# A change to a kernel

A Trainium2 kernel in Tile. Each change is traced through the code before it is run; then its result is given, and at the end why.

## The inputs

From the reference program:

~~~python
D_MODEL = 1024
BATCH = 1
SEQ = 256
DEPTH = 1
GRID_W = 64
CTX_LEN = 256
GLA_HEADS = 4
GLA_DK = 64
GLA_DV = 128
GLA_WIDTH = GLA_HEADS * GLA_DV
GATE_RANK = 16
GATE_NORMALIZER = 16.0
CHUNK = 64
POOL_WINDOWS = (2, 4, 8, 16)
POOL_GROUP = 128
POOL_WIDTH = POOL_GROUP * len(POOL_WINDOWS)
MIX_WIDTH = GLA_WIDTH + POOL_WIDTH
Q_COLS = GLA_HEADS * GLA_DK
K_COLS = GLA_HEADS * GLA_DK
V_COLS = GLA_WIDTH
G_COLS = GLA_WIDTH
A_COLS = 2 * GATE_RANK
P_COLS = POOL_WIDTH
OFF_K = Q_COLS
OFF_V = OFF_K + K_COLS
OFF_G = OFF_V + V_COLS
OFF_A = OFF_G + G_COLS
OFF_P = OFF_A + A_COLS
IN_COLS = OFF_P + P_COLS
N_GROUPS = 4
EXPERTS_PER_GROUP = 8
N_EXPERTS = N_GROUPS * EXPERTS_PER_GROUP
TOP_K_INNER = 2
D_EXPERT = 256
EPS = 1e-6
Q_BLOCK = 128
ROPE_THETA = 10000.0
GN_EPS = 1e-5
NEG_BIG = -1e30
A_HEADS = 8
A_HEAD_DIM = 64
IDX_HEADS = 8
IDX_DIM = 64
TOPK_MAX = 256
A_WIDTH = A_HEADS * A_HEAD_DIM
R_HEADS = 4
R_QK_DIM = 128
R_V_DIM = 256
R_WIDTH = R_HEADS * R_V_DIM
D_FF = 2816
def setup_inputs(seed=0):
    out = dict(first_inputs(seed))
    for name, value in second_inputs(seed + 1).items():
        if name != "x":
            out[name + "_2"] = value
    return out
def setup_inputs(seed=0):
    import zlib
    import numpy as np
    out = dict(_drawn_inputs(seed))
    spreads = {}
    factors = {'gla_norm_g': 2.784,
     'pool_scale': 3.337,
     'ffn1_norm_2': 4.737,
     'mix_norm_2': 2.789,
     'ret_gn_2': 6.997,
     'ffn2_norm_2': 5.49,
     'ple_norm_2': 8.0}
    for name, (base, spread) in spreads.items():
        noise = np.random.default_rng([zlib.crc32(name.encode()), seed]).standard_normal(out[name].shape)
        drawn = base * np.exp(spread * noise) if base else spread * noise
        out[name] = __import__('jax').numpy.asarray(drawn.astype(out[name].dtype))
    for name, factor in factors.items():
        out[name] = (out[name] * factor).astype(out[name].dtype)
    return out
~~~

## The kernel

This version passes the check below. Parts that the changes do not touch are left out, as marked.

~~~python
from contextlib import ExitStack, contextmanager
import numpy as np
import concourse.bass as bass
import concourse.tile as tile
from concourse import mybir
from concourse._compat import with_exitstack
F32 = mybir.dt.float32
F32R = mybir.dt.float32r
I32 = mybir.dt.int32
BF16 = mybir.dt.bfloat16
AF = mybir.ActivationFunctionType
ALU = mybir.AluOpType
AX = mybir.AxisListType
PSUM = bass.MemoryType.PSUM
P = 128
D = 1024
KD = 8
NE = 32
NU = 11
CAP = 32
NEG = -1e30
GONE = -3e38
TWO_PI_A = 6.28125
TWO_PI_B = float(np.float32(2 * np.pi - 6.28125))
TWO_PI_C = float(2 * np.pi - 6.28125 - float(np.float32(2 * np.pi - 6.28125)))
PI_SAFE = 3.1415925
def shape_constants():
# ... lines 28 to 30 left out
    blocks = [
# ... lines 32 to 34 left out
        np.concatenate([k // 64 == m[:, 0:32], k // 64 == m[:, 0:32] - 2, np.tile(np.arange(1, 33)[None, :], (P, 1)),
# ... lines 36 to 42 left out
    ]
    cst = np.stack(blocks, 1).astype(np.float32).reshape(P, -1)
    def window(n, w):
        lo = w // 2
        hi = w - 1 - lo
        i = np.arange(n)
        a, b = np.clip(i - lo, 0, n), np.clip(i + hi + 1, 0, n)
        mat = (i[None, :] >= a[:, None]) & (i[None, :] < b[:, None])
        return mat / (b - a)[:, None]
# ... lines 52 to 71 left out
def body(ctx: ExitStack, tc: tile.TileContext, I, out, dbg=None):
    nc = tc.nc
    mm = nc.tensor.matmul
    V, S, G = nc.vector, nc.scalar, nc.gpsimd
    cp = ctx.enter_context(tc.tile_pool(name="cp", bufs=1))
    xp = ctx.enter_context(tc.tile_pool(name="xp", bufs=1))
    gp4 = ctx.enter_context(tc.tile_pool(name="gp4", bufs=10))
    gp2 = ctx.enter_context(tc.tile_pool(name="gp2", bufs=7))
    gp1 = ctx.enter_context(tc.tile_pool(name="gp1", bufs=6))
    sp = ctx.enter_context(tc.tile_pool(name="sp", bufs=2))
    psa = ctx.enter_context(tc.tile_pool(name="psa", bufs=4, space=PSUM))
    psb = ctx.enter_context(tc.tile_pool(name="psb", bufs=4, space=PSUM))
    ends = {"left": ctx.enter_context(ExitStack()), "right": ctx.enter_context(ExitStack())}
    kinds, turn_of = {}, {}
    SHAPES = {"g4": ([P, 1024], F32), "raw": ([P, 2048], F32), "hi": ([P, 1024], F32R), "lo": ([P, 1024], F32R), "mw": ([P, 3, 2 * D], F32)}
    def weight_pools(side, *pools):
        ends[side].close()
        for kind in SHAPES:
            kinds[kind] = [x for x in kinds.get(kind, []) if x[0] != side]
            turn_of[kind] = 0
        for kind, bufs in pools:
            name = f"{kind}{side[0]}{sum(x[0] == side for x in kinds[kind])}"
            pool = ends[side].enter_context(tc.tile_pool(name=name, bufs=bufs, side=side, reuse_waits="tile"))
            kinds[kind] += [(side, pool)] * bufs
    def weight(kind, name=None, dt=None):
        of = kinds[kind]
        pool = of[turn_of[kind] % len(of)][1]
        turn_of[kind] += 1
        shape, dt0 = SHAPES[kind]
        return pool.tile(shape, dt or dt0, tag=kind, name=name or kind)
    def t4x(name, dt=F32):
        return weight("g4", name, dt)
    weight_pools("left", ("raw", 3), ("hi", 4), ("lo", 4), ("g4", 4))
    weight_pools("right", ("raw", 2), ("hi", 2), ("lo", 2))
    def acc():
        return psa.tile([P, 512], F32, tag="acc", name="acc")
    def bank():
        return psb.tile([P, 512], F32, tag="mm", name="mm")
    def small(n, name, bufs=2, dt=F32):
        return sp.tile([P, n], dt, tag=name, name=name, bufs=bufs)
    def t4(name, dt=F32):
        return gp4.tile([P, 1024], dt, tag="g4", name=name)
    def t2(name, dt=F32):
        return gp2.tile([P, 512], dt, tag="g2", name=name)
    def t1(name, dt=F32):
        return gp1.tile([P, 256], dt, tag="g1", name=name)
    def blocks(name, n, dt=F32, x=0):
        tiles = [(t4x if i < x else t4)(f"{name}{i}", dt).rearrange("p (a b) -> p a b", b=256) for i in range((n + 3) // 4)]
        return [tiles[k // 4][:, k % 4, :] for k in range(n)], tiles
    def blocks2(name, n, x=0):
        tiles = [(t4x if i < x else t4)(f"{name}{i}", F32R).rearrange("p (a i b) -> p a i b", a=2, i=2) for i in range(n // 2)]
        return [tiles[k // 2][:, k % 2] for k in range(n)]
    def show(name, ap):
        if dbg is not None and name in dbg:
            nc.sync.dma_start(dbg[name], ap)
    def v2(ap):
        return ap.rearrange("p (a b) -> p a b", a=2)
    def v4(ap):
        return ap.rearrange("p (a b) -> p a b", a=4)
    def load(src, a, b):
        t = weight("raw")
        v = t[:, : a * b].rearrange("p (a b) -> p a b", a=a)
        asked[:] = [nc.sync.dma_start(v, src)]
        return v
    asked = []
    behind = []
    @contextmanager
    def after(instructions):
        with ExitStack() as order:
            for i in instructions:
                order.enter_context(tc.issue_after(i.ins))
            yield
    def split(raw):
        a, b = raw.shape[1], raw.shape[2]
        hi = weight("hi")
        lo = weight("lo")
        h = hi[:, : a * b].rearrange("p (a b) -> p a b", a=a)
        l = lo[:, : a * b].rearrange("p (a b) -> p a b", a=a)
        with after(behind):
            split_act(h, l, raw)
        return h, l
    def kxn(w, k0, nk, c0, n):
        return load(w[k0 * P:(k0 + nk) * P, c0:c0 + n].rearrange("(k p) f -> p k f", p=P), nk, n)
    def split_act(hi, lo, src):
        S.copy(hi, src)
        return V.tensor_tensor(lo, src, hi.bitcast(F32), op=ALU.subtract)
    newton = []
    def rsqrt(ss, n, scale, eps, name, ss2=None):
# ... lines 160 to 185 left out
    def rms(xt):
        ss = small(2, "rmsss", 4)
        junk = gp2.tile([P, 1024], BF16, tag="g2", name="junk")
        for i in range(2):
            c = slice(i * 512, (i + 1) * 512)
            S.activation(junk[:, c], xt[:, c], AF.Square, accum_out=ss[:, i:i + 1])
        return rsqrt(ss[:, 0:1], 1, 1.0 / D, 1e-6, "rms", ss[:, 1:2])
    def row_bcast(dst, row, n):
        nc.sync.dma_start(dst, bass.AP(tensor=row.tensor, offset=row.offset, ap=[[0, P], [1, n]]))
        return dst
    cst = cp.tile([P, 4, P], F32, name="cst")
    ident, ones = cst[:, 0, :], cst[:, 1, :]
    iota, pow4, mine = cst[:, 3, 64:96], cst[:, 3, 96:107], cst[:, 3, 112:120]
    tri = t4("tri", F32R)[:, 0:640]
    LF, LB, SF, SB, AFW = (tri[:, i * P:(i + 1) * P] for i in range(5))
    csil = small(16, "csil", 1).rearrange("p (v k) -> p v k", v=2)
    for v, name in enumerate((I["c"][0], I["c_ctx"])):
        nc.scalar.dma_start(csil[:, v, :], name.rearrange("(p k) -> p k", k=KD))
    vrow = t1("vrow")[:20, :P]
    nc.scalar.dma_start(cst, I["cst"][:, 0:512].rearrange("p (a b) -> p a b", b=P))
    nc.scalar.dma_start(vrow[0:8, :], I["norm1_g"][0].rearrange("(k p) -> k p", p=P))
    nc.scalar.dma_start(vrow[8:12, :], I["pool_scale"][0].rearrange("(k p) -> k p", p=P))
    nc.scalar.dma_start(vrow[12:20, :], I["ret_gn_2"][0].rearrange("(k p) -> k p", p=P))
    b12 = t2("b12")[:12, :]
    nc.scalar.dma_start(b12, I["b_ada"][0].rearrange("(j n) -> j n", n=512))
    g2T = cp.tile([P, KD], F32, name="g2T")
    nc.scalar.dma_start(g2T.rearrange("p (b k) -> p b k", k=4), I["norm2_g"][0].rearrange("(b p k) -> p b k", p=P, k=4))
    xres = xp.tile([P, 2, D], F32, name="xres")
    xT2 = xp.tile([P, KD, 2, 256], F32R, name="xT2")
    xTh, xTl = xT2[:, :, 0, :], xT2[:, :, 1, :]
    cstr = cp.tile([P, 3, P], F32R, name="cstr")
    identr, onesr, strictr = (cstr[:, i, :] for i in range(3))
    CI = cp.tile([P, 2, 32], F32R, name="CI")
    vT = cp.tile([P, 20], F32, name="vT")
    sT = cp.tile([P, KD, 32], F32, name="sT")
    G.memset(sT, 0.0)
    S.activation(sT[:, :, 0:2], csil.rearrange("p v k -> p k v"), AF.Silu)
    ps = bank()
    nc.tensor.transpose(ps[:, :20], vrow, ident[:20, :20])
    V.tensor_copy(vT, ps[:, :20])
    V.tensor_copy(cstr, cst[:, 0:3, :])
    V.tensor_copy(CI, v2(cst[:, 3, 0:64]))
    g1T = vT[:, 0:8]
    pscT = vT[:, 8:12]
    rgnT = vT[:, 12:20]
    def tok_mm(pa, lhs, raw, n, starts, stops, kh, skip=(0, 0), k2s=(0, 1)):
        for k2 in k2s:
            hi, lo = split(raw[:, 2 * k2:2 * k2 + 2, :])
            for s, (h_, l_) in enumerate(lhs):
                for t in range(2):
                    c = slice(t * P, (t + 1) * P)
                    for kk in range(2):
                        k = 4 * kh + 2 * k2 + kk
                        o, z = pa[s][t][:, skip[s]:n], slice(skip[s], n)
                        mm(o, h_[k][:, c], hi[:, kk, z], start=k == starts, stop=False)
                        mm(o, l_[k][:, c], hi[:, kk, z], start=False, stop=False)
                        mm(o, h_[k][:, c], lo[:, kk, z], start=False, stop=k == stops)
    def tok_panel(lhs, w, c0, n, skip=(0, 0), between=None):
        pa = [(acc(), acc()) for _ in lhs]
        for kh in range(2):
            tok_mm(pa, lhs, kxn(w, 4 * kh, 4, c0, n), n, 0, KD - 1, kh, skip)
            if between:
                between()
        return pa
    def col_block(raw, x2, nk):
        hi, lo = split(raw)
        pb = bank()
        for k in range(nk):
            mm(pb, hi[:, k, :], x2[k], start=k == 0, stop=False, skip_group_check=True)
        for k in range(nk):
            mm(pb[:, 0:256], lo[:, k, :], x2[k][:, 0:256], start=False, stop=k == nk - 1, skip_group_check=True)
        return pb
    def halves(dst, pb):
        S.copy(dst, pb[:, 256:512])
        V.tensor_tensor(dst, dst, pb[:, 0:256], op=ALU.add)
    def down(w, nk, hh, hl, order=None, between=None):
        pa = [[acc() for _ in range(2)] for _ in range(2)]
        order = order or list(range(0, nk, 2))
        seq = [k + kk for k in order for kk in range(2)]
        def step(k, t, hi, lo, ns=(0, 1)):
            c = slice(t * P, (t + 1) * P)
            for n in ns:
                mm(pa[t][n], hh[k][:, c], hi[:, 0, n * 512:(n + 1) * 512], start=k == seq[0], stop=False)
            for n in ns:
                mm(pa[t][n], hl[k][:, c], hi[:, 0, n * 512:(n + 1) * 512], start=False, stop=False)
            for n in ns:
                mm(pa[t][n], hh[k][:, c], lo[:, 0, n * 512:(n + 1) * 512], start=False, stop=k == seq[-1])
        late = []
        for k0 in order:
            if between and k0 == order[len(order) // 2]:
                between()
            raw = kxn(w, k0, 2, 0, D)
            for kk in range(2):
                parts = split(raw[:, kk:kk + 1, :])
                step(k0 + kk, 0, *parts)
                if k0 + kk in seq[-4:]:
                    late.append((k0 + kk, parts))
                else:
                    step(k0 + kk, 1, *parts)
        for n in range(2):
            for k, parts in late:
                step(k, 1, *parts, ns=(n,))
        return pa
    def ffn_pair(wg, wu, c0, hh, hl, k0):
        rg, ru = kxn(wg, 0, 8, c0[0], 256), kxn(wu, 0, 8, c0[1], 256)
        for m in range(2):
            sg, su = t1("ffsg"), t1("ffsu")
            for dst, raw in ((sg, rg), (su, ru)):
                halves(dst, col_block(raw[:, :, m * P:(m + 1) * P], xT2_, KD))
            S.activation(sg, sg, AF.Silu)
            V.tensor_tensor(sg, sg, su, op=ALU.mult)
            split_act(hh[k0 + m], hl[k0 + m], sg)
    xTh_ = [xTh[:, k, :] for k in range(KD)]
    xTl_ = [xTl[:, k, :] for k in range(KD)]
    xT2_ = [xT2[:, k].rearrange("p i c -> p (i c)") for k in range(KD)]
    w_in = I["w_in"][0]
    w_ada = I["w_ada"][0].rearrange("(p k) f -> p k f", k=KD)
    def ada_half(b, k2):
        w = weight("raw").rearrange("p (j k f) -> p j k f", j=2, k=2)
        for j in range(2):
            nc.sync.dma_start(w[:, j], w_ada[:, 2 * k2:2 * k2 + 2, D * j + 512 * b:D * j + 512 * b + 512])
        return w
    halves_a = [ada_half(0, 0)]
    cin = [t4x("cin"), t4x("cin")]
    for t in range(2):
        nc.sync.dma_start(cin[t], I["ctx"][0, t * P:(t + 1) * P, :])
    halves_a.append(ada_half(0, 1))
    for t in range(2):
        nc.sync.dma_start(xres[:, t, :], I["x"][0, t * P:(t + 1) * P, :])
    halves_a += [ada_half(0, 2), ada_half(0, 3)]
    first = kxn(w_in, 0, 4, 0, 512)
    msel = small(4, "msel", 1).rearrange("p (j v) -> p j v", j=2)
    pairs = ident.rearrange("p (e j v) -> p e j v", e=2, j=2)[:, :, :, 0:2]
    V.tensor_tensor(msel, pairs[:, 0], pairs[:, 1], op=ALU.add)
    def ada_part(pa, w, k2):
        for kk in range(2):
            for j in range(2):
                i = 2 * kk + j
                mm(pa[32 * i:32 * i + 32, :], sT[:, 2 * k2 + kk, :], w[:, j, kk, :], start=k2 == 0,
                   stop=k2 == 3 and kk == 1, skip_group_check=True)
    gaT = [cp.tile([P, 4, 2], F32, name=f"gaT{b}") for b in range(2)]
    modT = [cp.tile([P, 4, 2, 2], F32, name=f"modT{b}") for b in range(2)]
    def ada_end(pa, b):
        for j in range(2):
            sel = ident[:12, 2 * j + b:2 * j + b + 1].to_broadcast([12, 32])
            mm(pa[32 * j:32 * j + 32, :], sel, b12, start=False, stop=True, skip_group_check=True)
        row = t2("modrow")
        S.copy(row, pa)
        pt = bank()
        for s in range(4):
            mm(pt[:, 4 * s:4 * s + 4], row[:, s * P:(s + 1) * P], msel.rearrange("p j v -> p (j v)"), start=True, stop=True)
        V.tensor_copy(modT[b], pt[:, 0:16].rearrange("p (s j v) -> p s j v", s=4, j=2))
        V.scalar_tensor_tensor(gaT[b], modT[b][:, :, 1, :], 1.0, g1T[:, 4 * b:4 * b + 4, None].to_broadcast([P, 4, 2]),
                               op0=ALU.add, op1=ALU.mult)
    def ada_wide(j):
        part = t4x("ada")
        G.memset(part, 0.0)
        nc.sync.dma_start(part[0:1, :], I["b_ada"][0:1, j * D:(j + 1) * D])
        return part
    def ada_step(part, j, k2):
        w = load(w_ada[:, 2 * k2:2 * k2 + 2, j * D:(j + 1) * D], 2, D)
        for kk in range(2):
            V.scalar_tensor_tensor(part, w[:, kk, :], sT[:, 2 * k2 + kk, 0:1], part, op0=ALU.mult, op1=ALU.add)
    def spread(part, add=None, mul=None):
        for n in range(2):
            c = slice(n * 512, (n + 1) * 512)
            pb = bank()
            mm(pb, ones, part[:, c], start=True, stop=True)
            if mul is None:
                S.copy(part[:, c], pb)
            else:
                V.scalar_tensor_tensor(part[:, c], pb, add, mul[:, c], op0=ALU.add, op1=ALU.mult)
    wa = t1("wa").rearrange("p (k f) -> p k f", f=32)
    wd = t2("wd")[:65, :]
    V.memset(wd, 0.0)
    def norm_T(src, name):
        xn = [t4("xn"), t4("xn")]
        dst, tiles = blocks(name, KD)
        rr = [rms(src[t]) for t in range(2)]
        for t in range(2):
            S.activation(xn[t], src[t], AF.Copy, scale=rr[t])
        for k2 in range(4):
            pb = bank()
            for kk in range(2):
                for t in range(2):
                    k = 2 * k2 + kk
                    nc.tensor.transpose(pb[:, kk * 256 + t * P: kk * 256 + (t + 1) * P],
                                        xn[t][:, k * P:(k + 1) * P], ident)
            V.tensor_copy(tiles[k2 // 2][:, 2 * (k2 % 2):2 * (k2 % 2) + 2, :], v2(pb))
        return dst, tiles
    cT, cTt = norm_T(cin, "cT")
    xT, xTt = norm_T([xres[:, 0, :], xres[:, 1, :]], "xT")
    cTh, cTht = blocks("cTh", KD, F32R)
    cTl, cTlt = blocks("cTl", KD, F32R)
    cL, xL = (cTh, cTl), (xTh_, xTl_)
    def modulate(b):
        for src, tiles, v, hs, ls in ((cT, cTt, 1, cTht, cTlt),
                                      (xT, xTt, 0, [xTh[:, 0:4, :], xTh[:, 4:8, :]], [xTl[:, 0:4, :], xTl[:, 4:8, :]])):
            for s in range(4):
                k = 4 * b + s
                V.tensor_scalar(src[k], src[k], gaT[b][:, s, v:v + 1], modT[b][:, s, 0, v:v + 1], op0=ALU.mult, op1=ALU.add)
            split_act(hs[b], ls[b], tiles[b])
            if v == 0:
                show(f"hT{b}", tiles[b])
    pa = bank()
    for k2 in range(4):
        ada_part(pa, halves_a[k2], k2)
    ada_end(pa, 0)
    modulate(0)
    halves_b = [ada_half(1, k2) for k2 in range(4)]
    nc.sync.dma_start(wa, w_in[:, 1536:1568].rearrange("(k p) f -> p k f", p=P))
    first = [first, kxn(w_in, 4, 4, 0, 512)]
    for i in range(2):
        for d in range(2):
            nc.sync.dma_start(wd[32 * i + 16 * d:32 * i + 16 * d + 16, 256 * d:256 * d + 256], I["w_decay"][0, d])
    nc.sync.dma_start(wd[64:65, :], I["b_decay"][0:1].rearrange("o d k -> o (d k)"))
    pq = [(acc(), acc()), (acc(), acc())]
    pa = bank()
    for k2 in range(2):
        tok_mm(pq, (cL, xL), first[0], 512, 0, KD - 1, 0, (256, 0), (k2,))
        ada_part(pa, halves_b[2 * k2], 2 * k2)
        ada_part(pa, halves_b[2 * k2 + 1], 2 * k2 + 1)
    ada_end(pa, 1)
    modulate(1)
    gsel = small(2, "gsel", 1)
    V.tensor_tensor(gsel, ident[:, 0:64:32], ident[:, 64:128:32], op=ALU.add)
    def gate_load():
        return [load(w_ada[:, k:k + 2, 5 * D:6 * D], 2, D) for k in (0, 4, 2, 6)]
    grow = cp.tile([P, 512], F32, name="grow")
    def gate_moe(ws_):
        pa = bank()
        for i in range(2):
            for kk in range(2):
                for kh in range(2):
                    for n in range(2):
                        j = 2 * kh + n
                        mm(pa[32 * j:32 * j + 32, :], sT[:, 4 * kh + 2 * i + kk, :],
                           ws_[2 * i + kh][:, kk, n * 512:(n + 1) * 512],
                           start=i == 0 and kk == 0, stop=i == 1 and kk == 1 and kh == 1, skip_group_check=True)
        for n in range(2):
            mm(pa[32 * n:32 * n + 32, :], ident[:12, 10 + n:11 + n].to_broadcast([12, 32]), b12, start=False, stop=True,
               skip_group_check=True)
        S.copy(grow, pa)
    tok_mm(pq, (cL, xL), first[1], 512, 0, KD - 1, 1, (256, 0))
    wah = weight("hi", "wah")[:, :512].rearrange("p (k f) -> p k f", k=KD)
    split_act(wah[:, :, 0:32], wah[:, :, 32:64], wa)
    aT = {}
    for s, (h_, l_) in (("c", cL), ("x", xL)):
        pb = bank()
        for k in range(KD):
            for w, x in ((wah, h_[k]), (wah[:, :, 0:32], l_[k]))[::1 if k == 0 else -1]:
                mm(pb[:w.shape[2], :256], w[:, k, :], x, start=k == 0 and x is h_[0], stop=k == KD - 1 and x is h_[k])
        t = t1("aT" + s)[:65, :]
        V.memset(t[64:65, :], 1.0)
        V.tensor_copy(t[0:64, :], pb[:64, :256])
        aT[s] = t
    tri0 = weight("raw")[:, 0:640]
    nc.sync.dma_start(tri0, I["cst"][:, 512:])
    S.copy(tri, tri0)
    la = [t4("la"), t4("la")]
    lt = [t4("lt"), t4("lt")]
    for i, s in enumerate("cx"):
        for t in range(2):
            pb = bank()
            c = slice(t * 512, (t + 1) * 512)
            mm(pb, aT[s][:, t * P:(t + 1) * P], wd, start=True, stop=True)
            last = S.activation(lt[i][:, c], pb, AF.Abs)
            V.tensor_scalar(la[i][:, c], pb, 0.0, None, op0=ALU.min)
    for i in range(2):
        with after([last]):
            last = S.activation(lt[i], lt[i], AF.Exp, scale=-1.0)
    for i in range(2):
        with after([last]):
            S.activation(lt[i], lt[i], AF.Ln, bias=1.0)
        V.tensor_tensor(la[i], la[i], lt[i], op=ALU.subtract)
    show("la", la[1])
    both = []
    for i in range(2):
        both.append((t4("lh", F32R), t4("ll", F32R)))
        split_act(*both[i], la[i])
    lac, lax = ([[x[:, t * 512:(t + 1) * 512] for x in both[i]] for t in range(2)] for i in range(2))
    def sums(o, terms):
        n = 2 * len(terms)
        for i, (mask, x, c) in enumerate((m, x, c) for m, both, c in terms for x in both):
            mm(o, mask, x[:, c], start=i == 0, stop=i == n - 1)
    wide = {}
    steps = [(j, k2) for j in (2, 3, 4) for k2 in range(4)]
    ada_share = iter((0, 1, 2, 2, 2, 2, 9, 9))
    def ada_some(n=None):
        for _ in range(next(ada_share) if n is None else n):
            if steps:
                j, k2 = steps.pop(0)
                if k2 == 0:
                    wide[j] = ada_wide(j)
                ada_step(wide[j], j, k2)
# ... lines 481 to 484 left out
    for t in range(2):
        S.copy(ck[:, t, :], pq[0][t][:, 256:512])
        S.copy(qk[:, t, :], pq[1][t])
    pv = tok_panel((cL, xL), w_in, 512, 512, (0, 0), ada_some)
    cv = v2(t4("cv"))
    v_ = v2(t4("v"))
    for t in range(2):
        S.copy(cv[:, t, :], pv[0][t])
        S.copy(v_[:, t, :], pv[1][t])
    show("qk", qk)
    ada_some(3)
    ek = t4("ek").rearrange("p (t d c) -> p t d c", t=2, d=2)
    F_, B_ = slice(0, 256), slice(256, 512)
# ... lines 498 to 519 left out
    dec = cp.tile([P, 2, 2, 4], F32, name="dec")
    pd = bank()
    sums(pd[:32, :], [(CI[:, t, :], lax[t], slice(0, 512)) for t in range(2)])
    drow = t2("drow")[:32, :]
    S.copy(drow, pd[:32, :])
    pd = bank()
    for u in range(4):
# ... lines 527 to 545 left out
    kbT = v4(t4("kbT"))
    for src, dst in ((eb, qbT), (enb, kbT)):
        for t in range(2):
            pb = bank()
            for u in range(4):
                nc.tensor.transpose(pb[:, u * P:(u + 1) * P], src[:, t, u // 2, (u % 2) * P:(u % 2) * P + P], ident)
            S.copy(dst[:, :, t * P:(t + 1) * P], v4(pb))
    gate_moe(gate_load())
    for d in range(2):
        for n in ((0, 1, 2) if d == 0 else (3, 2, 1)):
            r = slice((n % 2) * 64, (n % 2) * 64 + 64)
            pb = bank()
            for h in range(4):
                mm(pb[(h % 2) * 64:(h % 2) * 64 + 64, (h // 2) * P:(h // 2 + 1) * P],
                   est[r, n // 2, d, h * 64:(h + 1) * 64], v_[r, n // 2, h * P:(h + 1) * P],
                   start=True, stop=True)
            nn = n + 1 if d == 0 else n - 1
            for p2 in range(2):
# ... lines 564 to 566 left out
    for t in range(2):
        for d, mask in ((0, LF), (1, LB)):
# ... lines 569 to 571 left out
            for h in range(4):
                r = slice((h % 2) * 64, (h % 2) * 64 + 64)
                o = (pe, po)[h % 2][:, (h // 2) * P:(h // 2 + 1) * P]
                mm(o, kbT[r, 2 * d + h // 2, t * P:(t + 1) * P], qbT[r, 2 * d + h // 2, t * P:(t + 1) * P],
                   start=True, stop=True)
            w4 = w.rearrange("p (a b) c -> p a b c", b=2)
            for b, pb in ((0, pe), (1, po)):
                V.copy_predicated(w4[:, :, b, :], mask[:, None, :].to_broadcast([P, 2, P]).bitcast(I32),
                                  v2(pb[:, 0:256]))
        V.tensor_tensor(sc[t][0], sc[t][0], sc[t][1], op=ALU.add)
    catT, catt = blocks("catT", KD)
    cah, caht = blocks("cah", KD, F32R)
    cal, calt = blocks("cal", KD, F32R)
    pp = tok_panel((xL,), w_in, 1568, 512, (0, 0), ada_some)
    p_ = v2(t4("p_"))
    for t in range(2):
        S.copy(p_[:, t, :], pp[0][t])
    pm = load(I["poolmat"].rearrange("p (a b) -> p a b", b=256), 8, 256)
    wp = v4(t2("wp"))
    nc.sync.dma_start(wp, I["w_pool"][0].rearrange("g c d -> c g d"))
    mT = v4(t4("mT"))
    for g2 in range(2):
        pb = bank()
        for gi in range(2):
            g = 2 * g2 + gi
            for kt in range(2):
                mm(pb[:, gi * 256:(gi + 1) * 256], p_[:, kt, g * P:(g + 1) * P], pm[:, 2 * g + kt, :],
                   start=kt == 0, stop=kt == 1)
        S.copy(mT[:, 2 * g2:2 * g2 + 2, :], v2(pb))
    for g in range(4):
        pb = bank()
        mm(pb[:, :256], wp[:, g, :], mT[:, g, :], start=True, stop=True)
        S.activation(catT[4 + g], pb[:, :256], AF.Copy, scale=pscT[:, g:g + 1])
    split_act(caht[1], calt[1], catt[1])
    ada_some(16)
    gta, shm, gm = wide[2], wide[3], wide[4]
    experts = [list(range(3 * u, min(3 * u + 3, NE))) for u in range(NU)]
    wi, wo = {}, {}
    def unit_load(src, e, pieces=1):
        t = weight("mw")
        n = 2 * D // pieces
        for c in range(0, 2 * D, n):
            nc.sync.dma_start(t[:, :len(e), c:c + n], src[:, :, c:c + n])
        return t
    def unit_loads(u, some=3):
        e = experts[u]
        a, b = e[0], e[-1] + 1
        for h in range(2):
            if h < some and (u, h) not in wi:
                wi[u, h] = unit_load(I["w_expert_in"][0, a:b, 512 * h:512 * h + 512, :].rearrange(
                    "e (p k) f -> p e (k f)", k=4), e, 4 if u == NU - 1 and h == 1 else 1)
        if some > 2 and u not in wo:
            wo[u] = unit_load(I["w_expert_out"][0, a:b].rearrange("e (p k) f -> p e (k f)", k=2), e)
    def channels(k):
        return slice(512 * (k // 4) + k % 4, 512 * (k // 4) + 512, 4)
# ... lines 627 to 634 left out
    def columns():
        pb = bank()
        for i, part in enumerate((shm, gm)):
            for n in range(2):
                j = 32 * (2 * i + n)
                mm(pb[j:j + 32, :], ones[:, 0:32], part[:, n * 512:(n + 1) * 512], start=True, stop=True)
        row = t2("modrow")
        S.copy(row, pb)
        pb = bank()
        for k in range(4):
            nc.tensor.transpose(pb[:, k * P:(k + 1) * P], row[:, channels(k)], ident)
        cols = pb.rearrange("p (k j c) -> p c j k", j=4, c=32)
        V.tensor_copy(shT.rearrange("p (j k) -> p j k", j=2), cols[:, 0, 0:2])
# ... lines 648 to 650 left out
        for k in range(2):
            for j in range(4):
                mm(pb[32 * j:32 * j + 32, 0:40], shT[:, 2 * j + k:2 * j + k + 1].to_broadcast([P, 32]), wr[:, 2 * j + k, :],
                   start=k == 0, stop=k == 1)
        row = small(40, "brow", 1)
        V.tensor_scalar(row, pb[:, 0:40], 1.0 / 32.0, None, op0=ALU.mult)
        mm(pb[:, 64:104], ones, row, start=True, stop=True)
        V.tensor_copy(base, pb[:, 64:104])
        V.memset(base[:, 4:8], GONE)
# ... lines 660 to 663 left out
    for t in range(2):
        ss = small(4, "oss")
        junk = t1("ojunk")[:, :P]
        for h in range(4):
            c0 = 256 * t + (h // 2) * P
            o = (pe, po)[h % 2][:, c0:c0 + P]
            r = slice((h % 2) * 64, (h % 2) * 64 + 64)
            mm(o, sc[t][0][:, h, :], v_[:, t, h * P:(h + 1) * P], start=True, stop=False, skip_group_check=True)
            for d in range(2):
                for cc in range(2):
                    n = 2 * t + cc
                    mm(o[cc * 64:cc * 64 + 64, :], qbT[r, 2 * d + h // 2, n * 64:(n + 1) * 64],
                       stt[d][r, n, h // 2, :], start=False, stop=d == 1, skip_group_check=True)
            S.activation(junk, o, AF.Square, accum_out=ss[:, h:h + 1])
            oo.append(o)
        orr.append(rsqrt(ss, 4, 1.0 / P, 1e-6, "orm"))
    weight_pools("right", ("mw", 1))
    pg = tok_panel((xL,), w_in, 1024, 512, (0, 0), ada_some)
    def ahead():
        columns()
        with after(asked):
            unit_loads(0, 1)
    sg = v2(t4("sg"))
    glg = t1("glg")[:, :P]
    row_bcast(glg, I["gla_norm_g"][0], P)
    for t in range(2):
# ... lines 690 to 693 left out
        for h in range(4):
            V.scalar_tensor_tensor(o_sb[:, h, :], oo[4 * t + h], orr[t][:, h:h + 1], sg[:, t, h * P:(h + 1) * P],
                                   op0=ALU.mult, op1=ALU.mult)
            nc.tensor.transpose(pt[:, h * P:(h + 1) * P], o_sb[:, h, :], ident)
        S.copy(catt[0][:, :, t * P:(t + 1) * P], v4(pt))
    split_act(caht[0], calt[0], catt[0])
    show("cat0", catt[0])
    show("cat1", catt[1])
    po = down(I["w_out"][0], KD, cah, cal, (4, 6, 0, 2), ahead)
    lg40 = small(80, "lg", 1).rearrange("p (t f) -> p t f", t=2)
# ... lines 704 to 707 left out
    def x1_tile(t):
# ... lines 709 to 711 left out
        for n in range(2):
            c = slice(n * 512, (n + 1) * 512)
            V.tensor_tensor(om[:, c], po[t][n], gta[:, c], op=ALU.mult)
            V.tensor_tensor(xres[:, t, c], xres[:, t, c], om[:, c], op=ALU.add)
            for kk in range(4):
                k = 4 * n + kk
                nc.tensor.transpose(pbs[n][:, kk * P:(kk + 1) * P], xres[:, t, channels(k)], ident)
            S.copy(x1T[t][:, 4 * n:4 * n + 4, :], v4(pbs[n]))
        rr.append(rms(xres[:, t, :]))
        rr_last.append(newton[-1])
    def logits(t):
        pl = bank()
        for k in range(KD):
            mm(pl[:, 0:40], x1T[t][:, k, :], wr[:, k, :], start=k == 0, stop=k == KD - 1)
        V.scalar_tensor_tensor(lg40[:, t, :], pl[:, 0:40], rr[t], base, op0=ALU.mult, op1=ALU.add)
    def gather_parts(t):
        for h in range(2):
            c = slice(512 * h, 512 * h + 512)
            src = xres[:, t, c].rearrange("p (c k) -> p k c", k=4)
            S.activation(v4(xrh[:, t, c]), src, AF.Copy, scale=rr[t])
            V.scalar_tensor_tensor(v4(xrl[:, t, c]), src, rr[t], v4(xrh[:, t, c]).bitcast(F32), op0=ALU.mult,
                                   op1=ALU.subtract)
    gtm = t4("gtm")
    with tc.high_priority():
        x1_tile(0)
        logits(0)
    x1_tile(1)
    logits(1)
    gather_parts(0)
    def gate_spread(row):
        for n in range(2):
            pb = bank()
            mm(pb, gsel[:, n:n + 1].to_broadcast([P, P]), row, start=True, stop=True)
            S.copy(gtm[:, n * 512:(n + 1) * 512], pb)
    gate_spread(grow)
    show("x1", xres)
    weight_pools("left", ("mw", 1), ("mw", 2))
    turn_of["mw"] = len(wi)
# ... lines 750 to 752 left out
    def place(b):
# ... lines 754 to 758 left out
        for t in ((0, 1) if b == 0 else (slice(0, 2),)):
            shape = [P, n, 32] if b == 0 else [P, 2, n, 32]
            last = V.tensor_tensor(p4[:, t], (iota[:, None, :] if b == 0 else iota[:, None, None, :]).to_broadcast(shape),
                            s4[:, t, :, None].to_broadcast(shape), op=ALU.is_equal)
        places[b] = p4.rearrange("p t e s -> p t (e s)")
        xgs[b] = []
        return last
    def tops(src, n, name, then, dt=F32):
        w = src.shape[2]
        m8 = small(16, name + "m").rearrange("p (t n) -> p t n", t=2)
        wn = small(2 * w, name + "w", 1).rearrange("p (t n) -> p t n", t=2)
        k8 = small(16, name + "k").rearrange("p (t n) -> p t n", t=2)
        to = small(2 * w, name + "o", 1, dt).rearrange("p (t n) -> p t n", t=2)
        V.memset(k8, -GONE)
        for t in range(2):
            V.max(m8[:, t, :], src[:, t, :])
        V.tensor_copy(k8[:, :, 0:n], m8[:, :, 0:n])
        for t in range(2):
            V.match_replace(wn[:, t, :], k8[:, t, :], src[:, t, :], 2 * -GONE / 3)
        V.tensor_scalar(to, wn, 0.6 * -GONE, then[1], op0=then[0], op1=ALU.mult)
        return to, m8
# ... lines 780 to 784 left out
    pc = bank()
    mm(pc[:, 0:64], strictr, disp, start=True, stop=False, skip_group_check=True)
    mm(pc[:, 32:64], onesr, disp[:, 0, :], start=False, stop=False, skip_group_check=True)
    for t in range(2):
        mm(pc[:, 64:96], onesr, disp[:, t, :], start=False, stop=t == 1, skip_group_check=True)
    own = small(33, "own", 1).rearrange("p (u i) -> p u i", i=3)
    many = small(33, "many", 1)
# ... lines 792 to 814 left out
    with after([placed]):
        which = small(11, "which", 1)
        V.scalar_tensor_tensor(which, own[:, :, 2], 2.0, own[:, :, 1], op0=ALU.mult, op1=ALU.add)
        V.tensor_tensor(which, which, pow4, op=ALU.mult)
        ownsum = small(1, "ownsum")
        V.tensor_reduce(ownsum, which, axis=AX.X, op=ALU.add)
# ... lines 821 to 826 left out
        V.tensor_reduce(gp, e4, axis=AX.X, op=ALU.add)
        gate3 = cp.tile([P, 2, 33], F32, name="gate3")
# ... lines 829 to 833 left out
        V.tensor_tensor(gates, gates, dispf, op=ALU.mult)
        V.tensor_reduce(ws, gates, axis=AX.X, op=ALU.add)
        V.tensor_tensor(ws, ws, gp, op=ALU.mult)
# ... lines 837 to 840 left out
        V.tensor_tensor(many, many, limit, op=ALU.subtract)
        V.tensor_scalar(many, many, 0.0, None, op0=ALU.max)
# ... lines 843 to 847 left out
        V.tensor_copy(mosti, most)
        show("gates", gates)
        gate4 = small(88, "gate4", 1).rearrange("p (t u i) -> p t u i", t=2, i=4)
        gateu = gate3.rearrange("p t (u i) -> p t u i", i=3)
# ... lines 852 to 857 left out
        g3 = gsplit.rearrange("p t (e x) -> p t e x", x=2)
        split_act(g3[:, :, :, 0], g3[:, :, :, 1], gate4.rearrange("p t u i -> p t (u i)"))
    def beyond():
        over = nc.values_load(mosti[0:1, 0:1], min_val=0, max_val=256)
        with tc.If(over > 0):
            go = small(64, "go", 1).rearrange("p (t f) -> p t f", t=2)
            V.tensor_tensor(go, slot[:, :, 0:32], limit[:, None, 0:32].to_broadcast([P, 2, 32]), op=ALU.is_gt)
            V.tensor_tensor(go, go, gates, op=ALU.mult)
            h2T, _ = blocks("h2T", KD)
            for k in range(KD):
                pb = bank()
                for t in range(2):
                    for i, src in enumerate((xrh, xrl)):
                        mm(pb[:, t * P:(t + 1) * P], src[:, t, k * P:(k + 1) * P], identr, start=i == 0, stop=i == 1)
                S.activation(h2T[k], pb[:, 0:256], AF.Identity, bias=shT[:, k:k + 1], scale=gmT[:, k:k + 1])
            with tc.For_i(0, NE, 1) as e:
                excess = nc.values_load(loads[0:1, bass.ds(e, 1)], min_val=0, max_val=256)
                with tc.If(excess > 0):
                    e_in, e_out = I["w_expert_in"][0, bass.ds(e, 1)][0], I["w_expert_out"][0, bass.ds(e, 1)][0]
                    pair_ = [bank(), bank()]
# ... lines 878 to 888 left out
                    for m in range(2):
                        S.activation(ho[:, m, :], pair_[m][:, 0:256], AF.Silu)
                        V.tensor_tensor(ho[:, m, :], ho[:, m, :], pair_[m][:, 256:512], op=ALU.mult)
                    parts = [t4("part"), t4("part")]
                    for k in range(2):
                        nc.sync.dma_start(parts[k], e_out[k * P:(k + 1) * P, :])
                    for t in range(2):
                        for n in range(2):
                            pa = bank()
                            c = slice(n * 512, (n + 1) * 512)
                            for k in range(2):
                                mm(pa, ho[:, k, t * P:(t + 1) * P], parts[k][:, c], start=k == 0, stop=k == 1)
                            yo = t2("yo")
                            V.scalar_tensor_tensor(yo, pa, go[:, t, bass.ds(e, 1)], gtm[:, c], op0=ALU.mult, op1=ALU.mult)
                            V.tensor_tensor(xres[:, t, c], xres[:, t, c], yo, op=ALU.add)
    y = [(acc(), acc()), (acc(), acc())]
    def gather_mm(b, k2, pb, i, ts=(0, 1)):
        w = places[b].shape[2]
        for kk in range(2):
            k = 2 * k2 + kk
            for t in ts:
                mm(pb[:, kk * 256:kk * 256 + w], (xrh, xrl)[i][:, t, k * P:(k + 1) * P], places[b][:, t, :],
                   start=i == 0 and t == 0 and kk == 0, stop=i == 1 and t == 1, skip_group_check=True)
    def gather(b, k2, pb=None):
# ... lines 913 to 920 left out
        for kk in range(2):
# ... lines 922 to 932 left out
        V.tensor_reduce(gs, g8, axis=AX.X, op=ALU.add)
# ... lines 934 to 938 left out
    def tiles_of(q, w, c0):
        w = w[:, :, c0:c0 + 512]
        if q == NU - 1:
            return [w[:, 0], w[:, 0], w[:, 1], w[:, 1]]
        i = nc.s_assert_within((owner >> (2 * q)) & 3, 0, 2, skip_runtime_bounds_check_because=
                               "at most one of a unit's two bits is set: its second or its third expert is the owner")
        return [w[:, bass.ds(i, 1)]] + [w[:, i] for i in range(3)]
    def in_proj(st_, q, kh):
        if kh == 0:
            st_["hp"] = bank()
        for k2 in range(4):
            k = 4 * kh + k2
            for i, w in enumerate(tiles_of(q, wi[q, k // 4], (k % 4) * 512)):
                c = 128 * (q % 2) + 32 * i
                mm(st_["hp"][32 * i:32 * i + 32, :], xgs[q // 2][k // 4][:, k % 4, c:c + 32], w,
                   start=k == 0, stop=k == KD - 1, skip_group_check=True)
    def act(st_):
        sg = t1("esg")
        S.activation(sg, st_["hp"][:, 0:256], AF.Silu)
        V.scalar_tensor_tensor(sg, sg, st_["gs"], st_["hp"][:, 256:512], op0=ALU.mult, op1=ALU.mult)
        st_["sg"] = sg
    def turn(st_):
        tp = bank()
        for k in range(2):
            nc.tensor.transpose(tp[:, k * P:(k + 1) * P], st_["sg"][:, k:256:2], ident)
        st_["z"] = v2(t1("z"))
        V.tensor_copy(st_["z"], v2(tp[:, 0:256]))
    def out_proj(st_, q):
        oo = [bank(), bank()]
        for n in range(2):
            for k in range(2):
                for i, w in enumerate(tiles_of(q, wo[q], k * D + n * 512)):
                    r = slice(32 * i, 32 * i + 32)
                    mm(oo[n][r, :], st_["z"][:, k, r], w, start=k == 0, stop=k == 1, skip_group_check=True)
        st_["oo"] = oo
# ... lines 974 to 987 left out
    NB = (NU + 1) // 2
# ... lines 989 to 992 left out
        for k2 in range(4):
            gather_mm(0, k2, pbs[k2], 0, (t,))
    for k2 in range(4):
# ... lines 996 to 1044 left out
    weight_pools("left", ("raw", 5), ("hi", 6), ("lo", 6), ("g4", 4))
    def gain(row):
        return row_bcast(t4("gain"), row, D)
    def scaled(t, r, g):
        xn = t4("xn")
        for n in range(2):
            c = slice(n * 512, (n + 1) * 512)
            last = V.scalar_tensor_tensor(xn[:, c], xres[:, t, c], r, g[:, c], op0=ALU.mult, op1=ALU.mult)
        return xn, last
    def scaled_T(t, r, g, xn=None):
        xn = xn or scaled(t, r, g)[0]
        for n in range(2):
            pb = bank()
            for kk in range(4):
                k = 4 * n + kk
                nc.tensor.transpose(pb[:, kk * P:(kk + 1) * P], xn[:, k * P:(k + 1) * P], ident)
            c = (slice(None), slice(4 * n, 4 * n + 4), slice(t * P, (t + 1) * P))
            last = split_act(xTh[c], xTl[c], v4(pb))
        return last
    def by_tile(norm, raws, n, each=None):
# ... lines 1065 to 1067 left out
        parts, outs = [[] for _ in raws], [[None, None] for _ in raws]
        ahead = 2 if norm is None or len(norm) == 3 else 0
        def rest(a=ahead, b=None):
            for i, r in pieces[a:b]:
                parts[i].append(split(r))
# ... lines 1073 to 1111 left out
        return outs
    def residual_norm(pa, row):
        def pre(t):
            for n in range(2):
                c = slice(n * 512, (n + 1) * 512)
                last = V.scalar_tensor_tensor(xres[:, t, c], pa[t][n], 0.5, xres[:, t, c], op0=ALU.mult, op1=ALU.add)
            return last
        return pre, lambda t: rms(xres[:, t, :]), gain(row)
# ... lines 1120 to 1124 left out
        def each(t, o, c):
            S.activation(sgs[t], o[0][:, 0:256], AF.Silu)
            V.tensor_tensor(sgs[t], sgs[t], o[1][:, 0:256], op=ALU.mult)
        def finish(t):
            pt = bank()
            for m in range(2):
                nc.tensor.transpose(pt[:, m * P:(m + 1) * P], sgs[t][:, m * P:(m + 1) * P], ident)
            for m in range(2):
                tk = slice(t * P, (t + 1) * P)
                split_act(hh[m][:, tk], hl[m][:, tk], pt[:, m * P:(m + 1) * P])
# ... lines 1135 to 1145 left out
    def in_turn(engine, f, *args, **kw):
        with after(turns.setdefault(engine, [])):
            turns[engine] = [f(*args, **kw)]
    turns = {"v": [scattered]}
    def pre_x2(t):
        if t:
            return turns["v"][0]
        junk = gp2.tile([P, 1024], BF16, tag="g2", name="junk")
        def square(src, dst):
            in_turn("s", S.activation, junk[:, 0:512], src, AF.Square, accum_out=dst)
        V.tensor_tensor(xres[:, 0, 0:512], y[0][0], fng[:, 0:512], op=ALU.mult)
# ... lines 1157 to 1166 left out
    def scale_x2(t):
        w = small(1, "x2w")
        V.tensor_scalar(w, s1[t][:, 0:1], s1[t][:, 1:2], 1e-6, op0=ALU.add, op1=ALU.mult)
        V.tensor_scalar(w, w, s2[t][:, 0:1], 1e-12 * D, op0=ALU.add, op1=ALU.add)
        return rsqrt(s2[t][:, 1:2], 1, 1.0 / D, 0.0, "rms", w)
    pa = ffn((pre_x2, scale_x2, g_next, squares), I["ffn1_w_gate_2"][0], I["ffn1_w_up_2"][0], I["ffn1_w_down_2"][0])
# ... lines 1173 to 1178 left out
    posi = cp.tile([P, 2], I32, name="posi")
    nc.sync.dma_start(posi, I["positions_2"][0].rearrange("(t p) -> p t", p=P))
    inv = cp.tile([P, 96], F32, name="inv")
    row_bcast(inv, I["invfreq"], 96)
    posf = cp.tile([P, 2], F32, name="posf")
# ... lines 1184 to 1186 left out
    sin = cp.tile([P, 2, 96], F32, name="sin")
    cos = cp.tile([P, 2, 96], F32, name="cos")
# ... lines 1189 to 1197 left out
    V.tensor_tensor(cos, ang, kr, op=ALU.add)
# ... lines 1199 to 1204 left out
    pq = by_tile(norm, [[kxn(w2i, 4 * kh, 4, 640, 512) for kh in range(2)]], 512)[0]
    show("x3", xres)
    def rope(dst, src, t, heads, half):
        o = 0 if half == 32 else 32
        cb = cos[:, t, None, None, o:o + half].to_broadcast([P, heads, 2, half])
# ... lines 1210 to 1216 left out
        V.tensor_tensor(d4, s4, cb, op=ALU.mult)
# ... lines 1218 to 1220 left out
        V.tensor_tensor(d4[:, :, 1, :], d4[:, :, 1, :], tb, op=ALU.add)
    def rope_T(dst, pa, heads, half):
        for t in range(2):
            raw, rot = t2("zq"), t2("zr")
            S.copy(raw, pa[t])
            rope(rot, raw, t, heads, half)
            pb = bank()
            for u in range(4):
                nc.tensor.transpose(pb[:, u * P:(u + 1) * P], rot[:, u * P:(u + 1) * P], ident)
            S.copy(dst[:, :, t * P:(t + 1) * P], v4(pb))
    iqT, aqT = v4(t4("iqT")), v4(t4("aqT"))
    ikT = cp.tile([P, 256], F32, name="ikT")
    akT = cp.tile([P, 256], F32, name="akT")
    av = cp.tile([P, 2, 64], F32, name="av")
    iw = cp.tile([P, 2, 8], F32, name="iw")
# ... lines 1236 to 1334 left out
        pa = tok_panel((xL,), w2i, 2248 + 512 * n, 512)[0]
# ... lines 1336 to 1340 left out
    def retain_scores(h):
        rs = rss[h] = v2(t2("rs"))
        for jt in range(2):
            pb = bank()
            c = slice(jt * P, 256)
            mm(pb[:, c], rkT[:, h, jt * P:(jt + 1) * P], rqT[:, h, c], start=True, stop=True)
            V.tensor_tensor(rs[:, jt, c], pb[:, c], dmat[:, 4 * jt + h, c], op=ALU.mult)
# ... lines 1348 to 1363 left out
    def col_pair(w, c0, nk, x2):
        raw = kxn(w, 0, nk, c0, 256)
        cpr = v2(t2("cpr"))
        for m in range(2):
            halves(cpr[:, m, :], col_block(raw[:, :, m * P:(m + 1) * P], x2, nk))
        return cpr
    def pair(tiles, k2):
        return tiles[k2 // 2][:, 2 * (k2 % 2):2 * (k2 % 2) + 2, :]
    yr = blocks2("yr", KD, 4)
# ... lines 1373 to 1375 left out
    for k2 in range(4):
# ... lines 1377 to 1390 left out
        for m in range(2):
            split_act(yr[2 * k2 + m][:, 0, :], yr[2 * k2 + m][:, 1, :], sgr[:, m, :])
    def half_tanh(dst, src):
        S.activation(dst, src, AF.Tanh, scale=0.5)
    sga, sgat = blocks("sga", KD)
    sgb, sgbt = blocks("sgb", KD)
    for k2 in range(4):
        half_tanh(pair(sgat, k2), col_pair(w2i, 4296 + 256 * k2, KD, xT2_))
    for k2 in range(4):
# ... lines 1400 to 1402 left out
    for k2 in range(4):
# ... lines 1404 to 1406 left out
    for k2 in range(4):
# ... lines 1408 to 1410 left out
        V.tensor_tensor(g, g, a, op=ALU.add)
# ... lines 1412 to 1421 left out
    pa = ffn(norm, I["ffn2_w_gate_2"][0], I["ffn2_w_up_2"][0], I["ffn2_w_down_2"][0])
# ... lines 1423 to 1429 left out
    pa = down(I["w_ple_proj_2"][0], 2, [pph[:, 0, :], pph[:, 1, :]], [ppl[:, 0, :], ppl[:, 1, :]])
# ... lines 1431 to 1437 left out
    junk = gp2.tile([P, 1024], BF16, tag="g2", name="junk")
    def gated(t, ps, a, b, i):
        c = slice(a, b)
        half_tanh(gt[t][:, c], ps)
        V.scalar_tensor_tensor(gt[t][:, c], gt[t][:, c], 1.0, prj[t][:, c], op0=ALU.add, op1=ALU.mult)
        last = V.tensor_tensor(xres[:, t, c], xres[:, t, c], gt[t][:, c], op=ALU.add)
        S.activation(junk[:, c], xres[:, t, c], AF.Square, accum_out=fss[:, t, i:i + 1])
        return last
# ... lines 1446 to 1469 left out
    def end(t, c):
        V.scalar_tensor_tensor(gt[t][:, c], xres[:, t, c], rs[t], fg[:, c], op0=ALU.mult, op1=ALU.mult)
        nc.sync.dma_start(out[0, t * P:(t + 1) * P, c], gt[t][:, c])
    by_tile(None, [[kxn(I["w_ple_gate_2"][0], 4 * kh, 4, 512, 512) for kh in range(2)]], 512, finish)
_INS = [
# ... lines 1475 to 1480 left out
def kernel(**inputs):
# ... lines 1482 to 1489 left out
    for name, a in named.items():
        arrays[f"in_{name}_dram"] = a
        aps[name] = nc.dram_tensor(f"in_{name}_dram", a.shape, _mybir.dt.from_np(a.dtype), kind="ExternalInput").ap()
    o = nc.dram_tensor("out_0_dram", (1, 256, 1024), _mybir.dt.float32, kind="ExternalOutput").ap()
# ... lines 1494 to 1498 left out
~~~

## The check

Each version is built for the chip and then run in the instruction-level simulator with its race detector on. The run must end, and the outputs must be finite and agree with the reference within bounds. A version can fail by a data race, a semaphore race, a deadlock, NaN or inf, wrong values, a read of memory that it has not written, or a refusal by the build. The simulator fills memory that was never written with NaN and refuses most reads of bytes that still belong to an earlier tile. Tile gives a tile its slot at its first write; tiles of one tag take their slots in the order in which the code first writes them, while other ready work may be reordered; a deadlock over slots is found when the kernel is built.

## Change 1, to the kernel above

~~~diff
--- before.py
+++ after.py
@@ -228,9 +228,9 @@
     g1T = vT[:, 0:8]
     pscT = vT[:, 8:12]
     rgnT = vT[:, 12:20]
-    def tok_mm(pa, lhs, raw, n, starts, stops, kh, skip=(0, 0), k2s=(0, 1)):
+    def tok_mm(pa, lhs, raw, n, starts, stops, kh, skip=(0, 0), k2s=(0, 1), parts=None):
         for k2 in k2s:
-            hi, lo = split(raw[:, 2 * k2:2 * k2 + 2, :])
+            hi, lo = parts or split(raw[:, 2 * k2:2 * k2 + 2, :])
             for s, (h_, l_) in enumerate(lhs):
                 for t in range(2):
                     c = slice(t * P, (t + 1) * P)
@@ -321,8 +321,9 @@
         for kk in range(2):
             for j in range(2):
                 i = 2 * kk + j
-                mm(pa[32 * i:32 * i + 32, :], sT[:, 2 * k2 + kk, :], w[:, j, kk, :], start=k2 == 0,
-                   stop=k2 == 3 and kk == 1, skip_group_check=True)
+                last = mm(pa[32 * i:32 * i + 32, :], sT[:, 2 * k2 + kk, :], w[:, j, kk, :], start=k2 == 0,
+                          stop=k2 == 3 and kk == 1, skip_group_check=True)
+        return last
     gaT = [cp.tile([P, 4, 2], F32, name=f"gaT{b}") for b in range(2)]
     modT = [cp.tile([P, 4, 2, 2], F32, name=f"modT{b}") for b in range(2)]
     def ada_end(pa, b):
@@ -330,13 +331,14 @@
             sel = ident[:12, 2 * j + b:2 * j + b + 1].to_broadcast([12, 32])
             mm(pa[32 * j:32 * j + 32, :], sel, b12, start=False, stop=True, skip_group_check=True)
         row = t2("modrow")
-        S.copy(row, pa)
+        copied = S.copy(row, pa)
         pt = bank()
         for s in range(4):
             mm(pt[:, 4 * s:4 * s + 4], row[:, s * P:(s + 1) * P], msel.rearrange("p j v -> p (j v)"), start=True, stop=True)
         V.tensor_copy(modT[b], pt[:, 0:16].rearrange("p (s j v) -> p s j v", s=4, j=2))
         V.scalar_tensor_tensor(gaT[b], modT[b][:, :, 1, :], 1.0, g1T[:, 4 * b:4 * b + 4, None].to_broadcast([P, 4, 2]),
                                op0=ALU.add, op1=ALU.mult)
+        return copied
     def ada_wide(j):
         part = t4x("ada")
         G.memset(part, 0.0)
@@ -358,12 +360,14 @@
     wa = t1("wa").rearrange("p (k f) -> p k f", f=32)
     wd = t2("wd")[:65, :]
     V.memset(wd, 0.0)
-    def norm_T(src, name):
+    def normed(src):
         xn = [t4("xn"), t4("xn")]
-        dst, tiles = blocks(name, KD)
         rr = [rms(src[t]) for t in range(2)]
         for t in range(2):
             S.activation(xn[t], src[t], AF.Copy, scale=rr[t])
+        return xn
+    def turned(xn, name):
+        dst, tiles = blocks(name, KD)
         for k2 in range(4):
             pb = bank()
             for kk in range(2):
@@ -373,25 +377,25 @@
                                         xn[t][:, k * P:(k + 1) * P], ident)
             V.tensor_copy(tiles[k2 // 2][:, 2 * (k2 % 2):2 * (k2 % 2) + 2, :], v2(pb))
         return dst, tiles
-    cT, cTt = norm_T(cin, "cT")
-    xT, xTt = norm_T([xres[:, 0, :], xres[:, 1, :]], "xT")
+    cT, cTt = turned(normed(cin), "cT")
+    xn = normed([xres[:, 0, :], xres[:, 1, :]])
     cTh, cTht = blocks("cTh", KD, F32R)
     cTl, cTlt = blocks("cTl", KD, F32R)
     cL, xL = (cTh, cTl), (xTh_, xTl_)
-    def modulate(b):
-        for src, tiles, v, hs, ls in ((cT, cTt, 1, cTht, cTlt),
-                                      (xT, xTt, 0, [xTh[:, 0:4, :], xTh[:, 4:8, :]], [xTl[:, 0:4, :], xTl[:, 4:8, :]])):
-            for s in range(4):
-                k = 4 * b + s
-                V.tensor_scalar(src[k], src[k], gaT[b][:, s, v:v + 1], modT[b][:, s, 0, v:v + 1], op0=ALU.mult, op1=ALU.add)
-            split_act(hs[b], ls[b], tiles[b])
-            if v == 0:
-                show(f"hT{b}", tiles[b])
+    def modulate(b, v, src, tiles, hs, ls):
+        for s in range(4):
+            k = 4 * b + s
+            V.tensor_scalar(src[k], src[k], gaT[b][:, s, v:v + 1], modT[b][:, s, 0, v:v + 1], op0=ALU.mult, op1=ALU.add)
+        return split_act(hs[b], ls[b], tiles[b])
     pa = bank()
     for k2 in range(4):
-        ada_part(pa, halves_a[k2], k2)
-    ada_end(pa, 0)
-    modulate(0)
+        last = ada_part(pa, halves_a[k2], k2)
+    with after([last]):
+        xT, xTt = turned(xn, "xT")
+    copied = ada_end(pa, 0)
+    c_in = (1, cT, cTt, cTht, cTlt)
+    x_in = (0, xT, xTt, [xTh[:, 0:4, :], xTh[:, 4:8, :]], [xTl[:, 0:4, :], xTl[:, 4:8, :]])
+    behind[:] = [copied, modulate(0, *c_in)]
     halves_b = [ada_half(1, k2) for k2 in range(4)]
     nc.sync.dma_start(wa, w_in[:, 1536:1568].rearrange("(k p) f -> p k f", p=P))
     first = [first, kxn(w_in, 4, 4, 0, 512)]
@@ -401,12 +405,14 @@
     nc.sync.dma_start(wd[64:65, :], I["b_decay"][0:1].rearrange("o d k -> o (d k)"))
     pq = [(acc(), acc()), (acc(), acc())]
     pa = bank()
+    parts = split(first[0][:, 0:2, :])
+    behind[:] = [modulate(0, *x_in)]
     for k2 in range(2):
-        tok_mm(pq, (cL, xL), first[0], 512, 0, KD - 1, 0, (256, 0), (k2,))
+        tok_mm(pq, (cL, xL), first[0], 512, 0, KD - 1, 0, (256, 0), (k2,), parts)
+        parts = None
         ada_part(pa, halves_b[2 * k2], 2 * k2)
         ada_part(pa, halves_b[2 * k2 + 1], 2 * k2 + 1)
-    ada_end(pa, 1)
-    modulate(1)
+    behind[:] = [ada_end(pa, 1), modulate(1, *c_in), modulate(1, *x_in)]
     gsel = small(2, "gsel", 1)
     V.tensor_tensor(gsel, ident[:, 0:64:32], ident[:, 64:128:32], op=ALU.add)
     def gate_load():
@@ -428,7 +434,9 @@
         S.copy(grow, pa)
     tok_mm(pq, (cL, xL), first[1], 512, 0, KD - 1, 1, (256, 0))
     wah = weight("hi", "wah")[:, :512].rearrange("p (k f) -> p k f", k=KD)
-    split_act(wah[:, :, 0:32], wah[:, :, 32:64], wa)
+    with after(behind):
+        split_act(wah[:, :, 0:32], wah[:, :, 32:64], wa)
+    behind[:] = []
     aT = {}
     for s, (h_, l_) in (("c", cL), ("x", xL)):
         pb = bank()
~~~

### Trace

**Step 1. The diff, hunk by hunk.**
- `tok_mm`: new argument `parts=None`, used as `hi, lo = parts or split(...)`. Touches the order of `hi`/`lo` tiles.
- `ada_part`: returns its last matmul.
- `ada_end`: keeps and returns `S.copy(row, pa)`.
- `norm_T` becomes `normed` (rms, scaled `xn`) and `turned` (transposes into four `mm` banks, copies into `g4` tiles).
- `modulate` handles one stream per call and returns the V subtraction; the two `show` calls go.
- The x transposes move behind `ada_part` on the first bank, under `after([last])`.
- `behind` is set three times, and `parts = split(first[0][:, 0:2, :])` is hoisted above the x modulation.
- `wah` is split under `after(behind)`, then `behind` is cleared.

**Step 2. Names and arguments.** Does each call reach the right parameters? `c_in` is `(1, cT, cTt, cTht, cTlt)`, and `modulate(b, v, src, tiles, hs, ls)` receives `0, *c_in`: v=1, then the lists in that order. `x_in` has v=0 with `xTh[:, 0:4, :]` and `xTh[:, 4:8, :]` as `hs`. The coefficients stay `gaT[b][:, s, v:v+1]`, s from 0 to 3, and k = 4b+s covers 0..3, then 4..7. `hi, lo = parts or split(...)` tests a two-tuple, which is true when given. First trip: k2=0 uses the split of rows 0:2, the same slice that `2*k2:2*k2+2` gives. `parts = None` follows, so k2=1 splits rows 2:4 itself. Other callers take the default. Weights and rows still match.

**Step 3. Written before read.** Who writes `xT` before its modulation? `turned(xn, "xT")` is traced before `ada_end` and both x modulations. `xn` is filled in `normed` by `S.activation(xn[t], src[t], AF.Copy, scale=rr[t])`. The first `tok_mm` has kh=0, so k runs over 0..3. It reads `cTh[0..3]` from `modulate(0, *c_in)` and `xTh_[0..3]` from `modulate(0, *x_in)`; both are traced before the loop. The last `tok_mm`, kh=1, reads k=4..7, written by the two `modulate(1, ...)` calls in the preceding list. Tile derives the waits from these accesses, so all reads follow their writers.

**Step 4. `g4` slots in `gp4` (10).** Order of first writes: two `xn` for c, `cT0`, `cT1`, two `xn` for x, `xT0`, `xT1`, `cTh0`, `cTl0`: ten. This is the order of the old code too, since `blocks` only names tiles and the x writes still precede `modulate(0)`. `cTh1` is the eleventh and needs a release: the c `xn` pair ends at the c transposes, which depend on nothing later. `cTl1` takes the other. `tri` is written later still, and the x `xn` pair is free once the x transposes finish. The tag closes without a cycle.

**Step 5. PSUM banks, tag `mm` (4).** New order: the four c banks, `pa`, four x banks, `pt`, second `pa`. With `pa` held, x transposes rotate through the three others; each is emptied by `V.tensor_copy(tiles[...])`. Could the x transposes wait on something that needs `pt`? They need `xn`, from `xres` loads and `rms`, plus the NoSync edge to `last`. `last` needs `halves_a[3]` and `sT`. Neither needs `pt` or an x bank. `pa` is then read by `S.copy(row, pa)` and released. The `acc` tag keeps its four tiles for `pq`. No other bank shares the open group in `pa`: two live tiles never share one. Its flags are untouched: for each quadrant 32*i one start at k2=0, then additions, and `ada_end` adds with `start=False`. The Trainium skill scopes `first_mm` clearing to the bank and the written quadrants, so the four quadrant starts leave each other alone.

**Step 6. Raw slots.** Turns cycle over left, left, left, right, right. `halves_a` takes turns 0..3, `first[0]` turn 4 (right), `halves_b` turns 5..8, and `first[1]` turn 9 (right). Right pool: `halves_a[3]`, `first[0]`, `halves_b[3]`, `first[1]`. `halves_b[3]` follows the release of `halves_a[3]` by `ada_part`. `first[1]` needs a free slot, for example when both splits of `first[0]` end. Those splits carry edges to `copied`, `modulate(0, c)` and `modulate(0, x)` only; none of these needs `halves_b` or `first[1]`. The load order is unchanged.

**Step 7. Edges of `behind`.** First setting: [ACT copy, V subtraction]. The hoisted split's `S.copy` queues after the first, its subtraction after the second; neither predecessor reads `hi` or `lo`. Second setting: only the x subtraction, so the k2=1 split's ACT copy has no edge. The x modulation uses `split_act` directly, not `split`, so no self-edge arises. Third setting: copy of `ada_end(pa, 1)` and both modulations at b=1. They need `halves_b` and the second bank, not the kh=1 splits or `wah`. Is there a back path through `hi`? Turns: hoisted split 0, k2=1 at 1, kh=1 at 2 and 3 (left, four slots), `wah` at 4 (right). Each gets a fresh slot, so no release is awaited. `behind[:] = []` stops the edges before the later splits. The graph stays acyclic.

**Step 8. `after([last])` around `turned`.** `last` is a matmul's return value and `after` takes `i.ins`. Printed code uses `.ins` on ACT and DMA results; a matmul's result is not shown so used. The rest of that question is the builder's behaviour, not to be guessed. The edge reaches only TensorE instructions, the transposes; the V copies are ordered by data.

**Step 9. Other pools.** `g2` first writes: `wd`, the c `junk`, the x `junk`, `modrow`, all in the old order. `rmsss` has the same calls. `rsqrt` is partly left out, but its two pairs of calls keep their order. Engines and operands are those of the old instructions; TensorE output stays in PSUM and nothing moves to GpSimd.

**Step 10. Weighing.** Arithmetic is unchanged; the change alters order and adds acyclic edges. The riskiest new access is the x transposes running while `pa` holds a bank; `V.tensor_copy(tiles[k2 // 2]...)` empties their banks without waiting on anything later. The hoisted split is closed by `parts = None`. The forecast is a pass, with the remaining doubt on the matmul handle and builder ordering.

Verdict before the run: it passes the check (chance of passing: 88 in 100).

### Result

The version passed the check.

## Why change 1 passed

A near version read memory that it had not written, or went out of bounds:

~~~text
RuntimeError: Attempt to read data for sbuf tensor xT2_115 (id: 13) accessed memory that's uninitialized
~~~

From that version to this one:

~~~diff
--- before.py
+++ after.py
@@ -229,7 +229,7 @@
     pscT = vT[:, 8:12]
     rgnT = vT[:, 12:20]
-    def tok_mm(pa, lhs, raw, n, starts, stops, kh, skip=(0, 0), k2s=(0, 1)):
+    def tok_mm(pa, lhs, raw, n, starts, stops, kh, skip=(0, 0), k2s=(0, 1), parts=None):
         for k2 in k2s:
-            hi, lo = split(raw[:, 2 * k2:2 * k2 + 2, :])
+            hi, lo = parts or split(raw[:, 2 * k2:2 * k2 + 2, :])
             for s, (h_, l_) in enumerate(lhs):
                 for t in range(2):
@@ -406,8 +406,9 @@
     pq = [(acc(), acc()), (acc(), acc())]
     pa = bank()
+    parts = split(first[0][:, 0:2, :])
+    behind[:] = [modulate(0, *x_in)]
     for k2 in range(2):
-        tok_mm(pq, (cL, xL), first[0], 512, 0, KD - 1, 0, (256, 0), (k2,))
-        if k2 == 0:
-            behind[:] = [modulate(0, *x_in)]
+        tok_mm(pq, (cL, xL), first[0], 512, 0, KD - 1, 0, (256, 0), (k2,), parts)
+        parts = None
         ada_part(pa, halves_b[2 * k2], 2 * k2)
         ada_part(pa, halves_b[2 * k2 + 1], 2 * k2 + 1)
~~~

The place most likely to break was the x half of the first products. `tok_mm(pq, (cL, xL), first[0], ...)` reads `xTh_[k]` and `xTl_[k]`, views of `xT2`; for k = 0 to 3 these are first written by `modulate(0, *x_in)`, through `split_act(hs[b], ls[b], tiles[b])`. The rule, from the code and from how Tile tracks accesses in traced order: a read waits only for a writer traced before it. Here `behind[:] = [modulate(0, *x_in)]` stands above the `k2` loop, so both calls have that writer.

The near version traced it inside the loop, under `if k2 == 0`, after the first `tok_mm`. That call, with k2 = 0, reads k = 0 and 1, which nothing had written, and the message names `xT2_115` as uninitialized. The message names no instruction; these matmuls are the likely readers.

Hoisting `split(first[0][:, 0:2, :])` and passing `parts` keeps the first weight split traced ahead of the x modulation, as the near version had it, without moving the products ahead too. `parts = None` then makes k2 = 1 split rows 2:4 itself; without it the second trip would multiply by the weights of rows 0:2 (not run).

On a chip. No chip run of this version is shown, and a pass in the simulator leaves that open.

The trace in hindsight. The forecast was right, and Step 3 decided it: both b=0 modulations "are traced before the loop".

Step 3 is false in "The first `tok_mm` has kh=0, so k runs over 0..3": with `(k2,)` the first call covers k = 0 and 1, the second 2 and 3.

Step 9 is false in "`g2` first writes: `wd`, the c `junk`, the x `junk`, `modrow`": `b12` comes first, and `rms` runs once per t, so the list up to the first `modrow` is `b12`, `wd`, four `junk`, `modrow`, seven for seven slots. The order is still the old one.

Step 5's "New order: the four c banks, `pa`, four x banks" leaves out the first `mm` bank, `ps`, which holds the `vrow` transpose and is emptied by `V.tensor_copy(vT, ps[:, :20])`; its conclusion stands.

Step 8's open doubt, the matmul handle's `.ins`, is settled by the pass. Step 9 leaned on the partly hidden `rsqrt`.

To carry over. When a modulation or other producer is moved later past products to favour another split, check that each view the products read is written by an instruction traced earlier; hoist the split, not the products.
